# A change to a kernel

A Trainium2 kernel in Tile. Each change is traced through the code before it is run; then its result is given, and at the end why.

## The inputs

From the reference program:

~~~python
D_MODEL = 1024
BATCH = 1
SEQ = 128
DEPTH = 1
DEC_BATCH = 1
DEC_SEQ = 1024
PAST_LEN = 128
GRID_W = 64
MIX_WIDTH = D_MODEL
LRU_WIDTH = MIX_WIDTH // 2
LRU_BLOCKS = 8
LRU_BLOCK_W = LRU_WIDTH // LRU_BLOCKS
LRU_CONV_WIDTH = 4
LRU_CONV_PAD_LEFT = 2
LRU_C = 8.0
RET_WIDTH = MIX_WIDTH - LRU_WIDTH
RET_HEADS = 4
RET_HEAD_DIM = RET_WIDTH // RET_HEADS
RET_CHUNK = 128
IN_WIDTH = 2 * LRU_WIDTH + 4 * RET_WIDTH
FFN_HIDDEN = ((8 * D_MODEL // 3 + 127) // 128) * 128
FFN_CONV_WIDTH = 3
N_MOD = 6
EPS = 1e-6
kernel_name = 'hymba_rglru_retention_convffn_dit_step'
~~~

## The kernel

This version passes the check below. Lines that stand in the diff are not repeated here, as marked.

~~~python
import numpy as np
import concourse.bass as bass
import concourse.tile as tile
# ... lines 4 to 9 stand in the diff
D = 1024
T = 1152
NB = 3
BW = 384
NT = 9
KD = 8
LW = 512
FH = 2816
NF = 22
# ... lines 19 to 26 stand in the diff
    def __call__(self):
        self.i += 1
        return self.v[self.i % len(self.v)]
def body(tc, I, O):
    nc = tc.nc
    V, S, G, PE, Q = nc.vector, nc.scalar, nc.gpsimd, nc.tensor, nc.sync
    from contextlib import ExitStack
    ctx = ExitStack()
    with ctx:
        cp_ = ctx.enter_context(tc.tile_pool(name="cst", bufs=1))
        wp = ctx.enter_context(tc.tile_pool(name="wp", bufs=1))
        hp = ctx.enter_context(tc.tile_pool(name="hp", bufs=16))
        pp = ctx.enter_context(tc.tile_pool(name="pp", bufs=1, space=bass.MemoryType.PSUM))
        dp = ctx.enter_context(tc.tile_pool(name="dp", bufs=1, space=bass.MemoryType.DRAM))
        ps = pp.tile([128, 8, 512], F32, name="ps")
        ysc = dp.tile([NT, KD, 128, 128], F32, name="ysc")
        x2sc = dp.tile([NT, 128, D], F32, name="x2sc")
        rvec = dp.tile([2, 4, 128], F32, name="rvec")
        tvec = dp.tile([4, 256], F32, name="tvec")
        mrow = dp.tile([2, 2, D], F32, name="mrow")
        def new(n):
# ... lines 48 to 61 stand in the diff
            return wp.tile([128, 1024], F32R, name="wh", tag="wh", bufs=3)
        def wl():
            return wp.tile([128, 1024], F32R, name="wl", tag="wl", bufs=3)
        def ht_(n=U, dt=F32R, name="h"):
            return hp.tile([128, n], dt, name=name, tag="h")
        pj = tc.tile_pool(name="pj", bufs=1)
        pq = pj.__enter__()
        def u_(name, n=U, dt=F32):
            return pq.tile([128, n], dt, name=name, tag="u", bufs=16)
        def t_(name, n, bufs):
            return pq.tile([128, n], F32, name=name, tag=name, bufs=bufs)
        def pc(o, n=1):
            return par[:, o:o + n]
        hh = [ht_(name="hh") for _ in range(KD)]
        hl = [ht_(name="hl") for _ in range(KD)]
        def b3(v):
            return v.rearrange("p (b n) -> p b n", b=NB)
        def psg(b0):
            return ps[:, b0:b0 + NB, 0:BW]
        gb = Rot([0, 3])
# ... lines 82 to 172 stand in the diff
        na, y, s, s2, p = (sm[:, 16 * i:16 * i + 16] for i in range(1, 6))
        V.tensor_scalar(na, lamdec, -1.0, None, MUL)
        V.tensor_tensor(na, na, lamdec, ALU.min)
        G.tensor_tensor(y, ecol[:, 0:16], na, ALU.pow)
        V.tensor_scalar(s, y, 2.0, None, ADD)
        V.reciprocal(s, s)
        V.tensor_tensor(s, s, y, MUL)
        V.tensor_tensor(s2, s, s, MUL)
        V.tensor_scalar(p, s2, 1.0 / 15.0, None, MUL)
        for n in (13, 11, 9, 7, 5, 3):
            V.scalar_tensor_tensor(p, p, 1.0 / n, s2, ADD, MUL)
        V.scalar_tensor_tensor(p, p, 1.0, s, ADD, MUL)
        V.tensor_scalar(na, lamdec, -1.0, 0.0, MUL, ALU.max)
        V.scalar_tensor_tensor(p, p, 2.0, na, MUL, ADD)
        V.tensor_scalar(negsp, p[:, 0:8], -8.0, None, MUL)
        V.tensor_scalar(halfsp, p[:, 0:8], 4.0, None, MUL)
        ne = pc(P_NE, 28).rearrange("p (i h) -> p i h", h=4)
        rc = rcol.rearrange("p (i h) -> p i h", h=4)
        V.scalar_tensor_tensor(rc[:, 0:3], ne[:, 0:3], -1.0, p[:, None, 8:12].to_broadcast([128, 3, 4]), MUL, MUL)
        V.scalar_tensor_tensor(rc[:, 3:7], ne[:, 3:7], -1.0, p[:, None, 12:16].to_broadcast([128, 4, 4]), MUL, MUL)
        G.tensor_tensor(rcol, ecol, rcol, ALU.pow)
        vec = sm[:, 0:16]
        V.tensor_scalar(vec[:, 0:4], rcol[:, 4:8], pc(P_DL), None, ADD)
        V.tensor_copy(vec[:, 4:8], rcol[:, 12:16])
        V.tensor_copy(vec[:, 8:12], rcol[:, 0:4])
# ... lines 198 to 246 stand in the diff
                    V.scalar_tensor_tensor(xc[:, s:e], lx[:, s + j - 2:e + j - 2], cw[j], xc[:, s:e], MUL, ADD)
            xh, xl = u_("xh", dt=F32R), u_("xl", dt=F32R)
            S.activation(xh, xc, AF.Copy)
            V.tensor_tensor(xl, xc, xh.bitcast(F32), SUB)
            gw = [a.rearrange("p (g m) -> p g m", m=128) for a in wgt]
            def gate(i, dst):
                g = gb()
                gemm_T(g, (gw[0][:, i, :], gw[1][:, i, :]), [xh], [xl])
                S.activation(b3(dst), psg(g), AF.Sigmoid, bias=pc(P_GB + 4 * i + c))
            bufs = []
            for d in range(2):
# ... lines 258 to 267 stand in the diff
                ns, hs = negsp[:, 4 * d + c:4 * d + c + 1], halfsp[:, 4 * d + c:4 * d + c + 1]
                h0 = pc(P_H0 + 4 * d + c)
                S.activation(Tt, P, AF.Tanh, scale=hs)
                S.activation(P, P, AF.Exp, scale=ns)
                V.tensor_tensor(Qq, Qq, xc, MUL)
                V.scalar_tensor_tensor(Tt, P, 1.0, Tt, ADD, MUL)
                V.scalar_tensor_tensor(P, Tt, 2.0, Tt, SUB, MUL)
                S.activation(P, P, AF.Sqrt, scale=-1.0)
                V.tensor_scalar(Tt, Tt, -1.0, 1.0, MUL, ADD)
                V.tensor_tensor(Qq, Qq, P, MUL)
                if d == 0:
                    V.tensor_tensor_scan(P[:, 0:128], Tt[:, 0:128], Qq[:, 0:128], 0.0, MUL, ADD)
                    V.tensor_tensor_scan(P[:, 128:], Tt[:, 128:], Qq[:, 128:], h0, MUL, ADD)
                    V.tensor_copy(nlru[:, c:c + 1], P[:, 0:1])
                else:
                    V.tensor_tensor_scan(P[:, 0:128][:, ::-1], Tt[:, 0:128][:, ::-1], Qq[:, 0:128][:, ::-1],
                                         0.0, MUL, ADD)
                    V.tensor_tensor_scan(P[:, 128:][:, ::-1], Tt[:, 128:][:, ::-1], Qq[:, 128:][:, ::-1],
                                         h0, MUL, ADD)
                    V.tensor_copy(nlru[:, 4 + c:5 + c], P[:, 127:128])
            Pf, Pb = bufs[0][0], bufs[1][0]
            V.tensor_tensor(Pf, Pf, Pb, ADD)
# ... lines 290 to 304 stand in the diff
            for i in range(2):
                Q.dma_start(msk[:, 128 * (i + 1):128 * (i + 2)], rvec[i, h:h + 1].to_broadcast([128, 128]))
            mT, hf, hb = (msk[:, i * 128:(i + 1) * 128] for i in range(3))
            bc = lambda a: a[:, None, :].to_broadcast([128, 3, 128])
            tf, tb = rcol[:, 4 + h:5 + h], rcol[:, 20 + h:21 + h]
            gf, gbk = rcol[:, 8 + h:9 + h], rcol[:, 24 + h:25 + h]
            SB = RSB.rearrange("p (c e) -> p c e", e=128)
            Q.dma_start(SB[:, 7], I["sret"][1, h])
            sf = t_("sf", 128, 2)
            Q.dma_start(sf, I["sret"][0, h])
            tl = lambda v, t: v[:, t * 128:(t + 1) * 128]
            for blk in (2, 1, 0):
                b = sbk()
                for i in range(3):
                    PE.transpose(ps[:, b, i * 128:(i + 1) * 128], tl(RK, 3 * blk + i), ident)
                kb = t_("kb", BW, 2)
                S.activation(kb, ps[:, b, 0:BW], AF.Copy, scale=tb)
                S.activation(RKF[:, blk * BW:(blk + 1) * BW], ps[:, b, 0:BW], AF.Copy, scale=tf)
                b = sbk()
                for i in range(3):
                    PE.transpose(ps[:, b, i * 128:(i + 1) * 128], tl(RV, 3 * blk + i), ident)
                S.activation(RVN[:, blk * BW:(blk + 1) * BW], ps[:, b, 0:BW], AF.Copy)
                for t in (3 * blk + 2, 3 * blk + 1, 3 * blk):
                    c = t - 1
                    if c == 0:
                        continue
                    b = sbk()
                    mm(ps[:, b, 0:128], tl(kb, t % 3), tl(RVN, t), True, True)
                    if c > 0:
                        V.scalar_tensor_tensor(SB[:, c - 1], SB[:, c], gbk, ps[:, b, 0:128], MUL, ADD)
                    else:
                        so = t_("so", 128, 1)
                        V.tensor_copy(so, ps[:, b, 0:128])
                        Q.dma_start(O["nret_bw"][h], so)
            for blk in range(3):
                b = sbk()
                for i in range(3):
                    t = 3 * blk + i
                    mm(ps[:, b, i * 128:(i + 1) * 128], tl(RK, t), tl(RQ, t), True, True)
                am, qf, qb = t_("am", BW, 1), t_("qf", BW, 1), t_("qb", BW, 1)
                r3 = lambda v: v.rearrange("p (c n) -> p c n", n=128)
                V.tensor_tensor(r3(am), r3(ps[:, b, 0:BW]), bc(mT[:, ::-1]), MUL)
                qs = RQ[:, blk * BW:(blk + 1) * BW]
                V.tensor_tensor(r3(qf), r3(qs), bc(hf), MUL)
                V.tensor_tensor(r3(qb), r3(qs), bc(hb), MUL)
                bo = sbk()
                bk = None
                for i in range(3):
                    t = 3 * blk + i
                    c = t - 1
                    o = ps[:, bo, i * 128:(i + 1) * 128]
                    mm(o, tl(am, i), tl(RVN, t), True, c < 0)
                    if c >= 0:
                        mm(o, tl(qb, i), SB[:, c], False, False)
                        mm(o, tl(qf, i), sf, False, True)
                    if c == 7:
                        continue
                    if bk is None:
                        bk = sbk()
                    kv = ps[:, bk, i * 128:(i + 1) * 128]
                    mm(kv, tl(RKF, t), tl(RVN, t), True, True)
                    if c >= 0:
                        s_new = t_("sf", 128, 2)
                        V.scalar_tensor_tensor(s_new, sf, gf, kv, MUL, ADD)
                        sf = s_new
                    else:
# ... lines 371 to 377 stand in the diff
                    st = bnst[:, 6 * i:6 * i + 6]
                    V.bn_stats(st, ps[:, bo, i * 128:(i + 1) * 128])
                    V.bn_aggr(bnag[:, 2 * i:2 * i + 2], st)
                var, rstd = gsc[:, 0:3], gsc[:, 3:6]
                V.tensor_scalar(var, ag[:, :, 1], EPS, None, ADD)
                G.tensor_tensor(rstd, var, mh[:, 0:3], ALU.pow)
                for i in range(3):
                    V.tensor_scalar(tl(on, i), ps[:, bo, i * 128:(i + 1) * 128], bnag[:, 2 * i:2 * i + 1],
                                    rstd[:, i:i + 1], SUB, MUL)
                b = sbk()
# ... lines 388 to 408 stand in the diff
        h2 = [fp.tile([128, KD, U], F32R, name="h2%d" % i) for i in range(2)]
        h2h, h2l = ([v[:, k, :] for k in range(KD)] for v in h2)
        woh = [ht_(D, name="woh") for _ in range(KD)]
        wol = [ht_(D, name="wol") for _ in range(KD)]
        g1 = fp.tile([128, 2048], F32, name="g1", tag="g")
        Y = {}
        def y_load(t, part):
            if part == 0:
                Y[t] = (wr(), wh(), wl())
            y, h, l = Y[t]
            sl = slice(0, 768) if part == 0 else slice(768, 1024)
            ks = slice(0, 6) if part == 0 else slice(6, 8)
            Q.dma_start(y[:, sl].rearrange("p (k i) -> p k i", i=128), ysc[t, ks].rearrange("k p i -> p k i"))
            S.activation(h[:, sl], y[:, sl], AF.Copy)
            V.tensor_tensor(l[:, sl], y[:, sl], h[:, sl].bitcast(F32), SUB)
        def wo_prep(k):
            raw = wr()
            Q.dma_start(raw, I["wout"][k])
            S.activation(woh[k], raw, AF.Copy)
            V.tensor_tensor(wol[k], raw, woh[k].bitcast(F32), SUB)
        def nat(pair, xh, xl, w_h, w_l, first, last):
            for h in range(2):
                for i, (a, w) in enumerate(((xh, w_h), (xh, w_l), (xl, w_h))):
                    mm(ps[:, pair + h, :], a, w[:, h * 512:(h + 1) * 512], first and i == 0, last and i == 2)
        def y_mm(t, k, pair):
            _, h, l = Y[t]
            sl = slice(k * 128, (k + 1) * 128)
            nat(pair, h[:, sl], l[:, sl], woh[k], wol[k], k == 0, k == KD - 1)
        def post(t, pair):
            xv = wr()
            Q.dma_start(xv, I["x"][t * 128:(t + 1) * 128])
            tm = fp.tile([128, D], F32, name="tm", tag="tm", bufs=2)
            c = 0 if t == 0 else 1
            V.tensor_tensor(tm.rearrange("p (h n) -> p h n", h=2), ps[:, pair:pair + 2, :],
                            g1[:, c * D:(c + 1) * D].rearrange("p (h n) -> p h n", h=2), MUL)
            V.tensor_tensor(xv, xv, tm, ADD)
            Q.dma_start(x2sc[t], xv)
            ss, rs = stat[:, t:t + 1], stat[:, 16 + t:17 + t]
            S.activation(tm, xv, AF.Square, accum_out=ss)
            V.tensor_scalar(ss, ss, 1.0 / D, EPS, MUL, ADD)
            G.tensor_tensor(rs, ss, mh[:, 0:1], ALU.pow)
            V.tensor_scalar(tm, xv, rs, None, MUL)
            ht = fp.tile([128, KD, 128], F32, name="ht", tag="ht")
            for q in range(2):
                b = sbk()
                for i in range(4):
                    k = 4 * q + i
                    PE.transpose(ps[:, b, i * 128:(i + 1) * 128], tm[:, k * 128:(k + 1) * 128], ident)
                for i in range(4):
                    k = 4 * q + i
                    S.activation(ht[:, k], ps[:, b, i * 128:(i + 1) * 128], AF.Identity,
                                 bias=Bc2[:, 8 * c + k:8 * c + k + 1], scale=Ac2[:, 8 * c + k:8 * c + k + 1])
            w = [v[:, :, t * 128:(t + 1) * 128] for v in h2]
            V.tensor_copy(w[0], ht)
            V.tensor_tensor(w[1], ht, w[0].bitcast(F32), SUB)
        pr = Rot([0, 2, 4])
        for c in range(2):
            Q.dma_start(g1[:, c * D:(c + 1) * D], mrow[0, c:c + 1].to_broadcast([128, D]))
        pairs = {}
        for t in range(3):
            pairs[t] = pr()
            y_load(t, 0)
        for k in range(6):
            wo_prep(k)
            for t in range(3):
                y_mm(t, k, pairs[t])
        wo_prep(6)
        wo_prep(7)
        for t in range(3):
            y_load(t, 1)
            for k in (6, 7):
                y_mm(t, k, pairs[t])
            post(t, pairs[t])
        for t in range(3, NT):
            p_ = pr()
            y_load(t, 0)
            y_load(t, 1)
            for k in range(KD):
                y_mm(t, k, p_)
            post(t, p_)
        acc = [ht_(D, F32, "acc") for t in range(NT)]
# ... lines 490 to 496 stand in the diff
            g = gb()
            gemm_T(g, w, h2h, h2l)
            S.activation(b3(cva), psg(g), AF.Identity, bias=pc(P_FB + n), scale=pc(P_FW + 9 * n + 4))
            S.activation(b3(gr), psg(g), AF.Copy)
            gs, cs = rs3(gr), rs3(cva)
            for j in range(9):
                dr, dc = j // 3 - 1, j % 3 - 1
                if dr == 0 and dc == 0:
                    continue
                wt = pc(P_FW + 9 * n + j)
                rl, rh, cl, ch = max(0, -dr), 16 - max(0, dr), max(0, -dc), 64 - max(0, dc)
                o = cs[:, rl:rh, cl:ch]
                V.scalar_tensor_tensor(o, gs[:, rl + dr:rh + dr, cl + dc:ch + dc], wt, o, MUL, ADD)
                if dr == 0:
                    o = cva[:, max(0, -dc):128 - max(0, dc)]
                    V.scalar_tensor_tensor(o, gr[:, max(0, dc):128 - max(0, -dc)], wt, o, MUL, ADD)
            S.activation(cva, cva, AF.Gelu_apprx_tanh)
        def ffn_up(n):
            cva = cvs[n % 2]
            w = prep(I["wffn"][n, 1])
            g = gb()
            gemm_T(g, w, h2h, h2l)
            V.tensor_tensor(b3(cva), b3(cva), psg(g), MUL)
            ah, al = A[n % 2]
            S.activation(ah, cva, AF.Copy)
            V.tensor_tensor(al, cva, ah.bitcast(F32), SUB)
            return ah, al
        pf = Rot([6, 0])
        AA = {}
        def down_mm(t, pair, n, w, first, last):
            ah, al = AA[n]
            sl = slice(t * 128, (t + 1) * 128)
            nat(pair, ah[:, sl], al[:, sl], w[0], w[1], first, last)
        def hv(v):
            return v.rearrange("p (h n) -> p h n", h=2)
        def ffn_down(n):
            w = prep(I["wdown"][n])
            for t in range(NT):
                pair = pf()
                down_mm(t, pair, n, w, True, True)
                if n == 0:
                    V.tensor_copy(hv(acc[t]), ps[:, pair:pair + 2, :])
                else:
                    V.tensor_tensor(hv(acc[t]), hv(acc[t]), ps[:, pair:pair + 2, :], ADD)
        ffn_gate(0)
        for n in range(NF):
# ... lines 543 to 553 stand in the diff
            if 0 < n < NF - 1:
                ffn_down(n - 1)
        fnw = fp.tile([128, D], F32, name="fnw", tag="tm", bufs=2)
        Q.dma_start(fnw, I["fnw"].to_broadcast([128, D]))
        for t in range(NT):
            c = 0 if t == 0 else 1
            x2 = wr()
            Q.dma_start(x2, x2sc[t])
            V.tensor_tensor(acc[t], acc[t], g2[:, c * D:(c + 1) * D], MUL)
            V.tensor_tensor(acc[t], acc[t], x2, ADD)
        wa, wb = prep(I["wdown"][NF - 2]), prep(I["wdown"][NF - 1])
        for t in range(NT):
            c = 0 if t == 0 else 1
            pair = pf()
            down_mm(t, pair, NF - 2, wa, True, False)
            down_mm(t, pair, NF - 1, wb, False, True)
            tm = wr()
            V.tensor_tensor(hv(tm), ps[:, pair:pair + 2, :], hv(g2[:, c * D:(c + 1) * D]), MUL)
            V.tensor_tensor(acc[t], acc[t], tm, ADD)
            ss, rs = stat[:, t:t + 1], stat[:, 16 + t:17 + t]
            S.activation(tm, acc[t], AF.Square, accum_out=ss)
            V.tensor_scalar(ss, ss, 1.0 / D, EPS, MUL, ADD)
            G.tensor_tensor(rs, ss, mh[:, 0:1], ALU.pow)
            V.scalar_tensor_tensor(acc[t], acc[t], rs, fnw, MUL, MUL)
            Q.dma_start(O["yp"] if t == 0 else O["ys"][(t - 1) * 128:t * 128], acc[t])
_OUTS = {"yp": (128, D), "ys": (1024, D), "nlru": (128, 8), "nret_fw": (4, 128, 128), "nret_bw": (4, 128, 128)}
def _pack(inputs):
    f = {k: np.asarray(v, dtype=np.asarray(v).dtype) for k, v in inputs.items()}
    col = lambda a, n: np.asarray(a).reshape(n, 128).T
    d = {}
    d["x"] = np.concatenate([f["x_prompt"][0], f["x_sample"][0]], 0)
    par = np.zeros((128, NP), np.float32)
    def put(o, a):
        par[:, o:o + a.shape[1]] = a
    put(P_N1, col(f["norm1_w"][0], 8))
    put(P_N2, col(f["norm2_w"][0], 8))
    put(P_CW, col(f["lru_conv_w"][0], 16))
    put(P_CB, col(f["lru_conv_b"][0], 4))
    for i, n in enumerate(("lru_ba_fw", "lru_bx_fw", "lru_ba_bw", "lru_bx_bw")):
        put(P_GB + 4 * i, col(f[n][0], 4))
    for i, s in enumerate(("fw", "bw")):
        put(P_LAM + 4 * i, col(f["lru_lambda_" + s][0], 4))
        put(P_H0 + 4 * i, col(f["state_lru_" + s][0, 0], 4))
    put(P_GN, col(f["ret_gn_w"][0], 4))
    bm = f["b_mod"][0].reshape(6, D)
    for i, m in enumerate((1, 0, 3, 4)):
        put(P_BM + 8 * i, col(bm[m], 8))
    put(P_FW, f["ffn_conv_w"][0].reshape(9, NF, 128).transpose(2, 1, 0).reshape(128, 9 * NF))
    put(P_FB, col(f["ffn_conv_b"][0], NF))
    p = np.arange(128, dtype=np.float32)
# ... lines 604 to 618 stand in the diff
    for i, n in enumerate(("lru_wa_fw", "lru_wx_fw", "lru_wa_bw", "lru_wx_bw")):
        for b in range(8):
            s = 64 * (b % 2)
            wg[b // 2, s:s + 64, i, s:s + 64] = f[n][0, b]
    d["wgate"] = wg.reshape(4, 128, 512)
    d["sret"] = np.stack([f["state_ret_fw"][0, 0], f["state_ret_bw"][0, 0]])
    d["wout"] = f["w_out"][0].reshape(2, 4, 128, D).transpose(1, 0, 2, 3).reshape(8, 128, D)
    g, u = (f[n][0].reshape(8, 128, NF, 128).transpose(2, 1, 0, 3).reshape(NF, 128, 1024)
            for n in ("ffn_w_gate", "ffn_w_up"))
    d["wffn"] = np.stack([g, u], 1)
    d["wdown"] = f["ffn_w_down"][0].reshape(NF, 128, D)
    d["fnw"] = f["final_norm_w"].reshape(1, D)
    return {k: np.ascontiguousarray(v) for k, v in d.items()}
def kernel(**inputs):
    import concourse.bacc as bacc
    from concourse.bass_utils import run_bass_kernel_spmd
    arrays = _pack(inputs)
    nc = bacc.Bacc("TRN2", target_bir_lowering=False, num_devices=1)
    I = {n: nc.dram_tensor("in_" + n, a.shape, mybir.dt.from_np(a.dtype), kind="ExternalInput").ap()
         for n, a in arrays.items()}
    O = {n: nc.dram_tensor("out_" + n, s, F32, kind="ExternalOutput").ap() for n, s in _OUTS.items()}
    with tile.TileContext(nc) as tc:
        body(tc, I, O)
    r = run_bass_kernel_spmd(nc, [{"in_" + n: a for n, a in arrays.items()}], core_ids=[0]).results[0]
    o = {n: np.asarray(r["out_" + n]) for n in _OUTS}
    nl = o["nlru"].reshape(128, 2, 4).transpose(1, 2, 0).reshape(2, 1, 1, LW)
    return (o["yp"][None], o["ys"][None], np.ascontiguousarray(nl[0]), np.ascontiguousarray(nl[1]),
            o["nret_fw"][None, None], o["nret_bw"][None, None])
~~~

## The check

Each version is built for the chip and then run in the instruction-level simulator with its race detector on. The run must end, and the outputs must be finite and agree with the reference within bounds. A version can fail by a data race, a semaphore race, a deadlock, NaN or inf, wrong values, a read of memory that it has not written, or a refusal by the build. The simulator fills memory that was never written with NaN and refuses most reads of bytes that still belong to an earlier tile. Tile gives a tile its slot at its first write; tiles of one tag take their slots in the order in which the code first writes them, while other ready work may be reordered; a deadlock over slots is found when the kernel is built. The race detector takes semaphore waits and drains, with what follows from them, as order. Queue order serves between TensorE's matmuls and transposes, except in the row-tile case below; on another engine it does not order a compute instruction's write after an earlier compute instruction's read, whatever the distance. It also counts as data races, when nothing orders them, two engines on one PSUM bank and 32-partition quadrant, reads included; two matmuls from different row tiles of one tiling mode into one bank and quadrant; and two Pool instructions in which different Q7 cores both read or both write the same 16 partitions, the cores being counted from each operand's start partition. A wait on an engine's compute instruction covers its earlier compute instructions. Most reads of SBUF or PSUM bytes last written under another tensor's name are refused, padding included.

## Change 1, to the kernel above

~~~diff
--- before.py
+++ after.py
@@ -4,6 +4,7 @@
 from concourse import mybir
 F32 = mybir.dt.float32
 F32R = mybir.dt.float32r
+BF16 = mybir.dt.bfloat16
 AF = mybir.ActivationFunctionType
 ALU = mybir.AluOpType
 MUL, ADD, SUB = ALU.mult, ALU.add, ALU.subtract
@@ -19,8 +20,8 @@
 EPS = 1e-6
 U = T
 P_N1, P_N2, P_CW, P_CB, P_GB, P_LAM, P_H0, P_GN = 0, 8, 16, 32, 36, 52, 60, 68
-P_BM, P_FW, P_FB, P_NE, P_DL, P_C = 72, 104, 302, 324, 352, 353
-NP = 369
+P_BM, P_FW, P_FB, P_NE, P_DL, P_C, P_BG = 72, 104, 302, 324, 352, 353, 369
+NP = 385
 class Rot:
     def __init__(self, views):
         self.v, self.i = views, -1
@@ -48,14 +49,12 @@
             uid[0] += 1
             return cp_.tile([128, n], F32, name="c%d" % uid[0])
         uid = [0]
-        ident, ones, par = new(128), new(128), new(NP)
+        ident, par = new(128), new(NP)
         silu_c, Ac1, Bc1, Ac2, Bc2 = (new(16) for _ in range(5))
-        sm = new(16 * 6)
         rcol, ecol = new(28), new(28)
         negsp, halfsp = new(8), new(8)
         stat, mh = new(32), new(8)
-        nlru, sel = new(8), new(4)
-        selA, selB = sel[:, 0:2], sel[:, 2:4]
+        nlru, b1c, gcol = new(8), new(16), new(16)
         def wr():
             return wp.tile([128, 1024], F32, name="wr", tag="wr", bufs=4)
         def wh():
@@ -82,91 +81,134 @@
         sbk = Rot([6, 7])
         def mm(out, l, r, start, stop):
             PE.matmul(out, l, r, start=start, stop=stop, skip_group_check=True)
-        def prep(src, n=1024):
-            raw, h, l = wr()[:, :n], wh()[:, :n], wl()[:, :n]
-            with tc.high_priority(offset=prep_off[0]):
+        def prep(src, n=1024, hl=None):
+            with tc.high_priority(offset=PREP):
+                raw, h, l = wr()[:, :n], *((wh()[:, :n], wl()[:, :n]) if hl is None else hl)
                 Q.dma_start(raw, src)
                 S.activation(h, raw, AF.Copy)
                 V.tensor_tensor(l, raw, h.bitcast(F32), SUB)
             return h, l
-        prep_off = [0]
-        def gemm_T(b0, w, xh, xl):
+        def gemm_T(b0, w, xh, xl, blks=(0, 1, 2), ks=None):
             h, l = (a.rearrange("p (k m) -> p k m", m=128) for a in w)
             nk = len(xh)
-            for k in range(nk):
+            for k in ks or range(nk):
                 for i, (a, x) in enumerate(((h, xh), (h, xl), (l, xh))):
-                    for b in range(NB):
-                        mm(ps[:, b0 + b, :BW], a[:, k, :], x[k][:, b * BW:(b + 1) * BW],
+                    for j, b in enumerate(blks):
+                        mm(ps[:, b0 + j, :BW], a[:, k, :], x[k][:, b * BW:(b + 1) * BW],
                            k == 0 and i == 0, k == nk - 1 and i == 2)
         Q.dma_start(par, I["par"])
         Q.dma_start(ident, I["ident"])
-        V.memset(ones, 1.0)
         V.memset(ecol, float(np.e))
-        V.memset(selA, 0.0)
-        V.memset(selA[:, 0:1], 1.0)
-        V.memset(selB, 0.0)
-        V.memset(selB[:, 1:2], 1.0)
         V.memset(mh, -0.5)
-        cc = pc(P_C, 16)
-        S.activation(silu_c, cc, AF.Silu)
-        def wm_chunk(j):
-            out = []
-            for q in range(4):
-                raw = wr()
-                Q.dma_start(raw, I["wm"][j, q])
-                out.append(raw.rearrange("p (k f) -> p k f", k=2))
-            return out
-        def cols(rows, n, bank, o):
-            for i in range(n):
-                PE.transpose(ps[:, bank, o + 2 * i:o + 2 * i + 2], rows[0:2, i * 128:(i + 1) * 128],
-                             ident[0:2, 0:2])
-        def colA(dst, src, k0, n, bo, nw):
+        S.activation(silu_c, pc(P_C, 16), AF.Silu)
+        def silu_rows(cb):
+            Q.dma_start(cb, I["crow"].to_broadcast([128, 2 * D]))
+            S.activation(cb, cb, AF.Silu)
+            return cb[:, 0:D], cb[:, D:2 * D]
+        def cond(v, k):
+            return v.rearrange("p (c k) -> p c k", c=2)[:, :, k]
+        def mod_dot(dst, k, raw, rows, junk):
             for c in range(2):
-                V.tensor_tensor(dst[:, 16 // 2 * c + k0:8 * c + k0 + n], src[:, :, c], pc(bo + k0, n), ADD)
-                if nw is not None:
-                    a = dst[:, 8 * c + k0:8 * c + k0 + n]
-                    V.scalar_tensor_tensor(a, a, 1.0, pc(nw + k0, n), ADD, MUL)
-        xt = [u_("xt", D) for t in range(NT)]
-        for t in range(NT):
+                V.scalar_tensor_tensor(junk if c == 0 else raw, raw, 1.0, rows[c], MUL, MUL,
+                                       accum_out=dst[:, 8 * c + k:8 * c + k + 1])
+        crow = silu_rows(pq.tile([128, 2 * D], F32, name="crow"))
+        V.tensor_scalar(b1c[:, 0:8], pc(P_BM, 8), 1.0, None, ADD)
+        V.tensor_scalar(b1c[:, 8:16], pc(P_BM + 24, 8), 1.0, None, ADD)
+        xt = {}
+        def x_load(t):
+            xt[t] = u_("xt", D)
             Q.dma_start(xt[t], I["x"][t * 128:(t + 1) * 128])
-        for t in range(NT):
-            ss = stat[:, t:t + 1]
-            junk = u_("junk", D)
-            S.activation(junk, xt[t], AF.Square, accum_out=ss)
+        def x_norm(t):
+            ss, rs = stat[:, t:t + 1], stat[:, 16 + t:17 + t]
+            S.activation(mj(), xt[t], AF.Square, accum_out=ss)
             V.tensor_scalar(ss, ss, 1.0 / D, EPS, MUL, ADD)
-            rs = stat[:, 16 + t:17 + t]
             G.tensor_tensor(rs, ss, mh[:, 0:1], ALU.pow)
             V.tensor_scalar(xt[t], xt[t], rs, None, MUL)
-        def mod_first(j):
-            ch = wm_chunk(j)
-            b = sbk()
-            for q in range(4):
-                for kk in range(2):
-                    k = 2 * q + kk
-                    mm(ps[0:2, b, :], silu_c[:, 2 * k:2 * k + 2], ch[q][:, kk, :], k == 0, k == 7)
-            rows = u_("rows", 512)
-            S.activation(rows[0:2, :], ps[0:2, b, :], AF.Copy)
-            b = sbk()
-            cols(rows, 4, b, 0)
-            src = ps[:, b, 0:8].rearrange("p (i c) -> p i c", c=2)
-            colA(Ac1, src[:, 0:2], 2 * j, 2, P_BM, P_N1)
-            colA(Bc1, src[:, 2:4], 2 * j, 2, P_BM + 8, None)
-            for k in (2 * j, 2 * j + 1):
-                g = gb()
-                for t in range(NT):
-                    PE.transpose(ps[:, g + t // 3, (t % 3) * 128:(t % 3 + 1) * 128],
-                                 xt[t][:, k * 128:(k + 1) * 128], ident)
-                th = u_("th")
-                S.activation(th[:, 0:128], ps[:, g, 0:128], AF.Identity,
-                             bias=Bc1[:, k:k + 1], scale=Ac1[:, k:k + 1])
-                S.activation(th[:, 128:BW], ps[:, g, 128:BW], AF.Identity,
-                             bias=Bc1[:, 8 + k:9 + k], scale=Ac1[:, 8 + k:9 + k])
-                S.activation(th[:, BW:].rearrange("p (b n) -> p b n", b=2), ps[:, g + 1:g + 3, 0:BW],
-                             AF.Identity, bias=Bc1[:, 8 + k:9 + k], scale=Ac1[:, 8 + k:9 + k])
-                V.tensor_copy(hh[k], th)
-                V.tensor_tensor(hl[k], th, hh[k].bitcast(F32), SUB)
-        for j in range(4):
-            mod_first(j)
+        def mj():
+            return pq.tile([128, D], BF16, name="mj")
+        tb4 = Rot([4, 5, 6, 7])
+        def mod_first(k):
+            b = tb4()
+            for j in range(KD):
+                mm(ps[0:2, b, 0:128], silu_c[:, 2 * j:2 * j + 2], msh[k][:, j * 128:(j + 1) * 128], j == 0, j == 7)
+            row = t_("sf", 128, 2)
+            S.activation(row[0:2, :], ps[0:2, b, 0:128], AF.Copy)
+            b = tb4()
+            PE.transpose(ps[:, b, 0:2], row[0:2, :], ident[0:2, 0:2])
+            V.tensor_scalar(cond(Bc1, k), ps[:, b, 0:2], pc(P_BM + 8 + k), None, ADD)
+            mod_dot(Ac1, k, msc[k], crow, mj())
+            V.tensor_scalar(cond(Ac1, k), cond(Ac1, k), b1c[:, k:k + 1], pc(P_N1 + k), ADD, MUL)
+        def h_block(k, blk):
+            b = tb4()
+            for i in range(3):
+                PE.transpose(ps[:, b, i * 128:(i + 1) * 128], xt[3 * blk + i][:, k * 128:(k + 1) * 128], ident)
+            th = t_("kb", BW, 2)
+            for c, lo, hi in ((0, 0, 128), (1, 128, BW)) if blk == 0 else ((1, 0, BW),):
+                S.activation(th[:, lo:hi], ps[:, b, lo:hi], AF.Identity,
+                             bias=Bc1[:, 8 * c + k:8 * c + k + 1], scale=Ac1[:, 8 * c + k:8 * c + k + 1])
+            sl = slice(blk * BW, (blk + 1) * BW)
+            V.tensor_copy(hh[k][:, sl], th)
+            V.tensor_tensor(hl[k][:, sl], th, hh[k][:, sl].bitcast(F32), SUB)
+        PREP = 0
+        msc, msh = {}, {}
+        def mod_load(k):
+            msc[k], msh[k] = wr(), wr()
+            Q.dma_start(msc[k], I["wm"][0, k])
+            Q.dma_start(msh[k], I["wms"][k])
+        first = [0, 4, 12, 16]
+        wfirst = []
+        mod_load(0)
+        for t in range(3):
+            x_load(t)
+        for k in range(1, KD):
+            if k < 5:
+                j = first[k - 1]
+                wfirst.append(prep(I["win"][j], hl=None if k < 4 else (u_("wh", D, F32R), u_("wl", D, F32R))))
+            mod_load(k)
+        for t in range(3):
+            x_norm(t)
+        for k in range(KD):
+            mod_first(k)
+            h_block(k, 0)
+            for j in range(4):
+                gemm_T(j, wfirst[j], hh, hl, (0,), (k,))
+        for t in range(3, NT):
+            x_load(t)
+            x_norm(t)
+        def m_evac(kind, c, dst):
+            def f(src, lo, hi):
+                d = b3(dst[0])[:, lo:hi]
+                if kind == "x":
+                    S.activation(d, src, AF.Identity, bias=pc(P_CB + c), scale=pc(P_CW + 8 + c))
+                    S.activation(b3(dst[1])[:, lo:hi], src, AF.Copy)
+                elif kind == "k":
+                    S.activation(d, src, AF.Copy, scale=128.0 ** -0.5)
+                else:
+                    S.activation(d, src, {"l": AF.Gelu_apprx_tanh, "g": AF.Silu}.get(kind, AF.Copy))
+            return f
+        early = {}
+        for j, (i, kind) in enumerate(zip(first, "xlkv")):
+            dst = [u_(kind + "0") for _ in range(2 if kind == "x" else 1)]
+            early[i] = dst
+            m_evac(kind, 0, dst)(ps[:, j:j + 1, :BW], 0, 1)
+        for blk in (1, 2):
+            for k in range(KD):
+                h_block(k, blk)
+        for j, (i, kind) in enumerate(zip(first, "xlkv")):
+            g = (0, 2)[j % 2]
+            gemm_T(g, wfirst[j], hh, hl, (1, 2))
+            m_evac(kind, 0, early[i])(ps[:, g:g + 2, :BW], 1, 3)
+        def mtile(i, kind, c):
+            if i in early:
+                return early[i]
+            dst = [u_(kind) for _ in range(2 if kind == "x" else 1)]
+            w = prep(I["win"][i])
+            g = gb()
+            gemm_T(g, w, hh, hl)
+            m_evac(kind, c, dst)(psg(g), 0, 3)
+            mod_step()
+            return dst
+        sm = u_("sm", 96)
         lamdec = sm[:, 0:16]
         V.tensor_copy(lamdec[:, 0:8], pc(P_LAM, 8))
         Q.dma_start(lamdec[:, 8:16], I["decay"].to_broadcast([128, 8]))
@@ -198,49 +240,39 @@
         V.tensor_copy(vec[:, 12:16], rcol[:, 16:20])
         b = sbk()
         PE.transpose(ps[0:16, b, 0:128], vec, ident)
-        vrow = t_("vrow", 128, 1)
+        vrow = t_("so", 128, 1)
         V.tensor_copy(vrow[0:16, :], ps[0:16, b, 0:128])
         for i in range(2):
             Q.dma_start(tvec[:, i * 128:(i + 1) * 128], vrow[4 * i:4 * i + 4, :])
             Q.dma_start(rvec[i], vrow[8 + 4 * i:12 + 4 * i, :])
-        def mod_rows(j, mk):
-            ch = wm_chunk(j)
-            acc2 = [mk() for _ in range(2)]
-            for k in range(KD):
-                for c in range(2):
-                    w = ch[k // 2][:, k % 2, :]
-                    sc = silu_c[:, 2 * k + c:2 * k + c + 1]
-                    if k == 0:
-                        V.tensor_scalar(acc2[c], w, sc, None, MUL)
-                    else:
-                        V.scalar_tensor_tensor(acc2[c], w, sc, acc2[c], MUL, ADD)
+        def mod_bg(m, k, dst, rows, junk):
+            raw = wr()
+            Q.dma_start(raw, I["wm"][m, k])
+            mod_dot(dst, k, raw, rows, junk)
+        def mod_gate(g, grow):
+            for c in range(2):
+                v = gcol[:, 8 * c:8 * c + 8]
+                V.tensor_tensor(v, v, pc(P_BG + 8 * g, 8), ADD)
             b = sbk()
-            mm(ps[0:2, b, :], selA, acc2[0], True, False)
-            mm(ps[0:2, b, :], selB, acc2[1], False, True)
-            rows = acc2[0]
-            S.activation(rows[0:2, :], ps[0:2, b, :], AF.Copy)
-            return rows, acc2[1]
-        mk1 = lambda: t_("macc", 512, 2)
-        def mod_cols(j, dst, k0, bo, nw):
-            rows, _ = mod_rows(j, mk1)
-            b = sbk()
-            cols(rows, 4, b, 0)
-            colA(dst, ps[:, b, 0:8].rearrange("p (i c) -> p i c", c=2), k0, 4, bo, nw)
-        def mod_gate(j, g, half, mk):
-            rows, bt = mod_rows(j, mk)
-            Q.dma_start(bt[0:2, :], I["bgate"][g, half:half + 1].to_broadcast([2, 512]))
-            V.tensor_tensor(rows[0:2, :], rows[0:2, :], bt[0:2, :], ADD)
-            Q.dma_start(mrow[g, :, half * 512:(half + 1) * 512], rows[0:2, :])
+            PE.transpose(ps[0:16, b, 0:128], gcol, ident)
+            S.activation(grow[0:16, :], ps[0:16, b, 0:128], AF.Copy)
+            Q.dma_start(mrow[g].rearrange("c (k n) -> (c k) n", n=128), grow[0:16, :])
+        todo = [(m, k) for m in (1, 2, 3) for k in range(KD)]
+        def mod_step():
+            if not todo:
+                return
+            m, k = todo.pop(0)
+            mod_bg(m, k, (Bc2, Ac2, gcol)[m - 1], crow, mj())
+            if m == 1:
+                V.tensor_scalar(cond(Bc2, k), cond(Bc2, k), pc(P_BM + 16 + k), None, ADD)
+            elif m == 2:
+                V.tensor_scalar(cond(Ac2, k), cond(Ac2, k), b1c[:, 8 + k:9 + k], pc(P_N2 + k), ADD, MUL)
+            elif k == 7:
+                mod_gate(0, t_("so", 128, 1))
         def lru(c):
-            wx = prep(I["win"][c])
-            wg = prep(I["win"][4 + c])
             wgt = prep(I["wgate"][c], 512)
-            g = gb()
-            gemm_T(g, wx, hh, hl)
-            lx, xc = u_("lx"), u_("xc")
+            xc, lx = mtile(c, "x", c)
             cw = [pc(P_CW + 4 * j + c) for j in range(4)]
-            S.activation(b3(xc), psg(g), AF.Identity, bias=pc(P_CB + c), scale=cw[2])
-            S.activation(b3(lx), psg(g), AF.Copy)
             for j in (0, 1, 3):
                 for lo, hi in ((0, 128), (128, T)):
                     s, e = (lo + 2 - j, hi) if j < 2 else (lo, hi - 1)
@@ -258,10 +290,7 @@
                 bufs.append((u_("P"), u_("Q")))
                 gate(2 * d, bufs[d][0])
                 gate(2 * d + 1, bufs[d][1])
-            g = gb()
-            gemm_T(g, wg, hh, hl)
-            gl = u_("gl")
-            S.activation(b3(gl), psg(g), AF.Gelu_apprx_tanh)
+            gl, = mtile(4 + c, "l", c)
             for d in range(2):
                 P, Qq = bufs[d]
                 Tt = u_("T")
@@ -290,15 +319,10 @@
             V.tensor_tensor(Pf, Pf, gl, MUL)
             Q.dma_start(ysc[:, 2 * c].rearrange("t p i -> p t i"), Pf.rearrange("p (t i) -> p t i", i=128))
         def ret(h):
-            wv = [prep(I["win"][8 + 4 * j + h]) for j in range(4)]
-            def proj(j, dst, fn, **kw):
-                g = gb()
-                gemm_T(g, wv[j], hh, hl)
-                S.activation(b3(dst), psg(g), fn, **kw)
-            RK, RV, RQ, RKF, RVN, RSB, RG = (u_(n) for n in ("rk", "rv", "rq", "rkf", "rvn", "rsb", "rg"))
-            proj(1, RK, AF.Copy, scale=128.0 ** -0.5)
-            proj(2, RV, AF.Copy)
-            proj(0, RQ, AF.Copy)
+            RK, = mtile(12 + h, "k", h)
+            RV, = mtile(16 + h, "v", h)
+            RQ, = mtile(8 + h, "q", h)
+            RKF, RVN, RSB = (u_(n) for n in ("rkf", "rvn", "rsb"))
             msk = t_("msk", BW, 1)
             tv = tvec[h:h + 1, :]
             Q.dma_start(msk[:, 0:128], bass.AP(tensor=tv.tensor, offset=tv.offset, ap=[[1, 128], [1, 128]]))
@@ -371,7 +395,7 @@
                         so = t_("so", 128, 1)
                         V.tensor_copy(so, kv)
                         Q.dma_start(O["nret_fw"][h], so)
-                on = t_("on", BW, 1)
+                on = t_("kb", BW, 2)
                 bnst, bnag, gsc = t_("bnst", 18, 2), t_("bnag", 6, 2), t_("gsc", 6, 2)
                 ag = bnag.rearrange("p (c n) -> p c n", n=2)
                 for i in range(3):
@@ -388,21 +412,14 @@
                 for i in range(3):
                     PE.transpose(ps[:, b, i * 128:(i + 1) * 128], tl(on, i), ident)
                 V.tensor_scalar(RQ[:, blk * BW:(blk + 1) * BW], ps[:, b, 0:BW], pc(P_GN + h), None, MUL)
-            proj(3, RG, AF.Silu)
+            RG, = mtile(20 + h, "g", h)
             V.tensor_tensor(RG, RG, RQ, MUL)
             Q.dma_start(ysc[:, 2 * h + 1].rearrange("t p i -> p t i"), RG.rearrange("p (t i) -> p t i", i=128))
-        mods = {
-            1: lambda: mod_cols(6, Bc2, 0, P_BM + 16, None),
-            2: lambda: mod_cols(7, Bc2, 4, P_BM + 16, None),
-            3: lambda: mod_cols(8, Ac2, 0, P_BM + 24, P_N2),
-            4: lambda: mod_cols(9, Ac2, 4, P_BM + 24, P_N2),
-            5: lambda: mod_gate(4, 0, 0, mk1),
-            6: lambda: mod_gate(5, 0, 1, mk1),
-        }
+        PREP = 500
         for s in range(8):
             (lru if s % 2 == 0 else ret)(s // 2)
-            if s in mods:
-                mods[s]()
+            mod_step()
+        assert not todo
         Q.dma_start(O["nlru"], nlru)
         pj.__exit__(None, None, None)
         fp = ctx.enter_context(tc.tile_pool(name="fp", bufs=1))
@@ -490,7 +507,14 @@
         A = [(ht_(name="ah"), ht_(name="al")) for _ in range(2)]
         gr, cvs = ht_(dt=F32, name="gr"), [ht_(dt=F32, name="cva") for _ in range(2)]
         rs3 = lambda v: v[:, 128:].rearrange("p (r c) -> p r c", c=64)
-        mk2 = lambda: fp.tile([128, 512], F32, name="macc2", tag="tm", bufs=2)
+        def silu_rows2():
+            out = []
+            for c in range(2):
+                v = fp.tile([128, D], F32, name="cr2", tag="tm", bufs=2)
+                Q.dma_start(v, I["crow"][:, c * D:(c + 1) * D].to_broadcast([128, D]))
+                S.activation(v, v, AF.Silu)
+                out.append(v)
+            return out
         def ffn_gate(n):
             cva = cvs[n % 2]
             w = prep(I["wffn"][n, 0])
@@ -543,11 +567,12 @@
             if n + 1 < NF:
                 ffn_gate(n + 1)
             AA[n] = ffn_up(n)
-            if n == 4:
-                mod_gate(10, 1, 0, mk2)
-            if n == 6:
-                mod_gate(11, 1, 1, mk2)
-            if n == 8:
+            if n == 1:
+                crow2 = silu_rows2()
+            if 2 <= n < 10:
+                mod_bg(4, n - 2, gcol, crow2, fp.tile([128, D], BF16, name="mj2", tag="ht"))
+            if n == 10:
+                mod_gate(1, fp.tile([128, 128], F32, name="grow", tag="tm", bufs=2))
                 g2 = fp.tile([128, 2048], F32, name="g2", tag="g")
                 for c in range(2):
                     Q.dma_start(g2[:, c * D:(c + 1) * D], mrow[1, c:c + 1].to_broadcast([128, D]))
@@ -604,15 +629,15 @@
     ne = np.stack([p + 1, 127 - p, 0 * p + 128, p + 1, 128 - p, p, 0 * p + 128], 1)
     put(P_NE, np.repeat(ne, 4, axis=1))
     par[127, P_DL] = 1.0
+    for i, m in enumerate((2, 5)):
+        put(P_BG + 8 * i, col(bm[m], 8))
     put(P_C, np.stack([col(f["c_ctx"], 8), col(f["c"][0], 8)], 2).reshape(128, 16))
     d["par"] = par
     d["ident"] = np.eye(128, dtype=np.float32)
-    wm = f["w_mod"][0].reshape(4, 2, 128, 6, D).transpose(3, 0, 2, 1, 4)
-    ch = [np.concatenate([wm[1][..., 256 * j:256 * j + 256], wm[0][..., 256 * j:256 * j + 256]], -1) for j in range(4)]
-    for m in (2, 3, 4, 5):
-        ch += [wm[m][..., :512], wm[m][..., 512:]]
-    d["wm"] = np.stack(ch).reshape(12, 4, 128, 1024)
-    d["bgate"] = np.stack([bm[2], bm[5]]).reshape(2, 2, 512)
+    wm = f["w_mod"][0].reshape(D, 6, 8, 128).transpose(1, 2, 3, 0)
+    d["wm"] = wm[[1, 3, 4, 2, 5]]
+    d["wms"] = f["w_mod"][0].reshape(8, 128, 6, 8, 128)[:, :, 0].transpose(2, 1, 0, 3).reshape(8, 128, 1024)
+    d["crow"] = np.concatenate([f["c_ctx"], f["c"][0]]).reshape(1, 2 * D)
     d["decay"] = np.concatenate([f["ret_decay_fw"], f["ret_decay_bw"]], 1)
     d["win"] = f["w_in"][0].reshape(8, 128, 24, 128).transpose(2, 1, 0, 3).reshape(24, 128, 1024)
     wg = np.zeros((4, 128, 4, 128), np.float32)
~~~

### Trace

1. Hunks in order.
 - Constants: `BF16`; `P_BG` = 369, `NP` = 385.
 - Constant tiles: `ones`, `sm`, `sel` go; `b1c`, `gcol` arrive.
 - `prep` takes `hl` and `PREP`; `gemm_T` takes `blks`, `ks`.
 - The opening is rewritten: `crow`, `mj`, `mod_dot`, `mod_first`, `h_block`, `mod_load`, four first matrices on banks 0-3, scratch banks 4-7, tags "wr", "u", "sf", "kb".
 - `m_evac`, `early`, `mtile`; `sm` becomes a "u" tile, `vrow` moves to "so".
 - `mod_bg`, `mod_gate`, `mod_step` replace `mod_rows`, `mod_cols`.
 - `lru` and `ret` use `mtile`; `on` moves to "kb"; `PREP = 500`.
 - FFN: `crow2` on "tm", `mj2` on "ht", `grow` on "tm".
 - Host: `wm`, `wms`, `crow`, `P_BG`.

2. Does SBUF still hold it? Rounding small tiles up to 32 bytes:
 - `hp` is 16 × 4608 = 73728; `wp` is 10 × 4096 = 40960; "u" is 16 × 4608 = 73728. Subtotal 188416.
 - "sf" 1024, "msk" 1536, "kb" 3072, "so" 512, am/qf/qb 4608, bnst/bnag/gsc 320: 11072.
 - `crow` 8192 and `mj` 2048: 10240.
 - Constants: 512 + 1568 + 320 + 256 + 64 + 160 + 160 = 3040.
 
 The total is 212768. The Trainium skill's SBUF page gives 224 KiB less 16 KiB of DMA scratch, 212992 bytes. The margin is very tight, but positive. After `pj` closes, `fp` holds 73728 + 8192 + 8192 + 4096 = 94208, under the 95040 that `pj` held.

3. "wr" has 4 buffers, yet eight `mod_load` calls and four preps precede `mod_first(0)`. Is that a slot deadlock? First-write order is msc0, msh0, raw0, msc1, msh1, raw1, msc2, msh2, and so on. The first four fill the slots. raw0 is freed by its own `S.activation` and `V.tensor_tensor`, so msh1 enters. raw1 needs msc0 or msh0. `mod_first(0)` needs only those two, `silu_c`, `crow`, `par` and `ident`, so it can run while the DMAs wait. It frees both; raw1 and msc2 enter, raw1 frees itself, msh2 enters. Then `mod_first(1)` frees two more.

4. Could a gemm written earlier in the code block `mod_first(1)`? `gemm_T(2, wfirst[2], ..., (0,), (0,))` needs raw2, which needs `mod_first(1)`, written later. `mod_first(1)` uses banks 7 and 4, the gemm bank 2; no data edge joins them, and ready work may pass unready work. The bank sequence is 4,5 | 6 | 7,4 | 5 | 6,7; reuse waits only on evacuations in `mod_first` and `h_block`, which never read `wfirst`. No cycle remains.

5. "wh"/"wl" have 3 buffers. Three first preps hold them; the fourth passes `hl` from "u". The "u" count is xt0-2 (3), wh/wl (2), xt3-8 (6), early x×2, l, k, v (5): 16 of 16. The seventeenth is `sm`, which needs one released; xt0-2 end with `h_block(7, 0)`, which waits on nothing later than itself. In `lru(0)` the live set is 5 early, xh, xl, four P/Q, T, perhaps `sm`: 13. `ret` needs 7 in all.

6. Accumulation. `k in ks or range(nk)` with `(0,)` is truthy, so k=0 sets start on i == 0 and k=7 sets stop on i == 2. Each of banks 0-3 holds one open group, and scratch stays in 4-7, so no `first_mm` clears another group's bits. `early` evacuates bank j into `b3(dst)[:, 0:1]`; later `gemm_T(g, ..., (1, 2))` uses banks g, g+1 and evacuates to `1:3`. For j = 0..3 the pairs are 0, 2, 0, 2. Tile orders same-bank engine pairs.

7. Written before read? Block 0 of `hh`, `hl` is written by `h_block(k, 0)` just before the gemm of that k; blocks 1 and 2 come before the second gemms. `row[0:2, :]` is written before its transpose and only those partitions are read. `gcol` needs 16 columns: k = 0..7 times two accumulators fill them before `mod_gate`. `mj` is never read.

8. Layout. `wms[nb, p, kc, n]` agrees with `msh[k][:, j*128:...]` and `silu_c[:, 2j:2j+2]`. `wm[[1,3,4,2,5]]` gives scale1, shift2, scale2, gate1, gate2; `(Bc2, Ac2, gcol)[m - 1]` follows that for m = 1, 2, 3, and m = 4 is gate2. Biases: `P_BM + 8` shift1, `+16` shift2, `b1c` = 1 + scale biases. `(dot + b1c) * norm_w` equals the old (1 + scale)·w. `mrow[g]` viewed as 16 rows of 128 follows column 8c + k.

9. `win` indices: old 8+4j+h gives q 8, k 12, v 16, g 20, as `mtile` uses; `xc, lx = mtile(c, "x", c)` matches `dst[0]` and `dst[1]`.

10. Does `assert not todo` hold? There are 24 entries. Uncached `mtile` calls: 2 in `ret(0)`, 3 × 2 in lru, 3 × 4 in ret, giving 20; plus 8 after the stages, 28. The list empties.

11. `mod_dot` legality: all operands start at partition 0 in SBUF, so no quadrant hang. The second pass writes `raw` over its own input element for element. The output `mj` is bf16 but `accum_out` is fp32. Would a builder check look at the bf16 output? The sum itself goes to fp32 columns; the Trainium skill does not say what the builder tests, nor that this instruction's accumulator sums. This stays an uncertainty.

12. `on` takes "kb" after the kb loop has ended; its readers are transposes before the next block. `vrow`, `grow` and `so` share one slot, each freed by its outgoing DMA.

13. FFN: `crow2` holds both "tm" slots from n = 1 to n = 9; `grow` comes at n = 10 and `fnw` after the loop. `mj2` fits the "ht" slot, whose last reader was `post`. `mrow[1]` is written before g2's load, on tracked DRAM. `np.concatenate` of `c_ctx` with `c[0]` needs a one-dimensional `c_ctx`; its shape is not printed.

14. Forecast: no fault was established. The riskiest new access is `msc[k], msh[k] = wr(), wr()` eight times over four slots; it is closed by `mod_first(k)` depending on nothing that waits for a later slot. Remaining risks are the very tight margin and the bf16 side output with an accumulator. The version is expected to pass.

Verdict before the run: it passes the check (chance of passing: 73 in 100).

### Result

The version passed the check.

## Why change 1 passed

A near version deadlocked:

~~~text
DeadlockException: Deadlock detected!
Tile wh_883 (needed by I-886, InstActivation from kernel.py::88) is waiting for a slot of tag 'wh' (without tag= or offset=, a tile's tag is its name) of pool 'wp' (bufs=3); all of that tag's slots are held by wh_131, wh_141, wh_151.
Tile msh_175 (needed by I-177, InstDMACopy from kernel.py::155) is waiting for a slot of tag 'u' of pool 'pj' (bufs=16); all of that tag's slots are held by msc_120, msc_136, msc_146, msc_156, msc_166, msc_170, msc_174, msh_147, msh_157, msh_167, msh_171, wh_160, wl_161, xt_124, xt_126, xt_128.
[cut]
~~~

From that version to this one:

~~~diff
--- before.py
+++ after.py
@@ -121,8 +121,10 @@
         def x_norm(t):
             ss, rs = stat[:, t:t + 1], stat[:, 16 + t:17 + t]
-            S.activation(u_("junk", D), xt[t], AF.Square, accum_out=ss)
+            S.activation(mj(), xt[t], AF.Square, accum_out=ss)
             V.tensor_scalar(ss, ss, 1.0 / D, EPS, MUL, ADD)
             G.tensor_tensor(rs, ss, mh[:, 0:1], ALU.pow)
             V.tensor_scalar(xt[t], xt[t], rs, None, MUL)
+        def mj():
+            return pq.tile([128, D], BF16, name="mj")
         tb4 = Rot([4, 5, 6, 7])
         def mod_first(k):
@@ -135,5 +137,5 @@
             PE.transpose(ps[:, b, 0:2], row[0:2, :], ident[0:2, 0:2])
             V.tensor_scalar(cond(Bc1, k), ps[:, b, 0:2], pc(P_BM + 8 + k), None, ADD)
-            mod_dot(Ac1, k, msc[k], crow, u_("junk", D))
+            mod_dot(Ac1, k, msc[k], crow, mj())
             V.tensor_scalar(cond(Ac1, k), cond(Ac1, k), b1c[:, k:k + 1], pc(P_N1 + k), ADD, MUL)
         def h_block(k, blk):
@@ -151,5 +153,5 @@
         msc, msh = {}, {}
         def mod_load(k):
-            msc[k], msh[k] = u_("msc", D), u_("msh", D)
+            msc[k], msh[k] = wr(), wr()
             Q.dma_start(msc[k], I["wm"][0, k])
             Q.dma_start(msh[k], I["wms"][k])
@@ -261,5 +263,5 @@
                 return
             m, k = todo.pop(0)
-            mod_bg(m, k, (Bc2, Ac2, gcol)[m - 1], crow, pq.tile([128, D], BF16, name="mj"))
+            mod_bg(m, k, (Bc2, Ac2, gcol)[m - 1], crow, mj())
             if m == 1:
                 V.tensor_scalar(cond(Bc2, k), cond(Bc2, k), pc(P_BM + 16 + k), None, ADD)
~~~

The riskiest place is the opening. `mod_load` fetches eight pairs before `mod_first(0)` is written, and the three `x_load` and the fourth `prep` come before it too.

In the near version all of these drew on tag "u": 16 + 3 + 2 = 21 tiles for 16 slots. `x_norm` and `mod_dot`, written later, took "u" slots for their junk. Slots of one tag go in the order of first writes, so no junk could pass `msh_175`. Yet `mod_dot`, the last reader of each `msc`, needed that junk. The message shows the ring: `msh_175` waits while seven `msc` hold slots, with four `msh`, `wh_160`, `wl_161` and three `xt`. The wait of `wh_883` is likely a consequence.

Here `msc[k], msh[k] = wr(), wr()` and `mj()` split the ring. "wr" has only 4 slots, but `mod_first(k)` needs only its own pair, `crow`, constants, "sf", "mj" and scratch banks, and nothing that waits for a later "wr" tile. Raw preps release their slots through their own copy and subtraction. `x_norm` no longer asks for "u", so its junk waits for no "u" slot.

The slot rule is Tile's order of first writes; the message shows the outcome. It is a build-time deadlock, so nothing of the near version reached a chip.

The trace in hindsight. The forecast was right. Steps 3 and 4 decided it: `mod_first(0)` frees msc0 and msh0, raw1 and msc2 enter, and `mod_first(1)` depends on no later "wr" tile. Step 5's "16 of 16" recounts as 3 + 2 + 6 + 5.

No step's conclusion proved false here, though step 3's "needs only" leaves out `b1c`, an "sf" slot and the single "mj" slot, which `x_norm` takes first; none of these waits for a later "wr" tile. Step 2's 212768 bytes recount.

The pass settles, for the build and the simulator, step 11's doubt over the bf16 junk beside an fp32 `accum_out`, step 13's unprinted shape of `c_ctx`, and the space margin. It settles nothing about the chip. Step 13 alone rested on an unprinted shape.

To carry over. When a change loads many tiles ahead of their consumers, check per tag whether the consumer that frees a slot must itself take a later slot of the same tag; a scratch tile on a tag of its own breaks such a ring.
